# A change to a kernel

A Trainium2 kernel in Tile for eight cores. Each change is traced through the code before it is run; then its result is given, and at the end why.

## The inputs

From the reference program:

~~~python
D_MODEL = 1024
BATCH = 1
SEQ = 256
DEPTH = 2
CHUNK = 64
Q_BLOCK = 128
ROPE_THETA = 10000.0
RMS_EPS = 1e-6
D_FF = 2816
DA_HEADS = 4
DA_HEAD_DIM = 64
DA_V_DIM = 2 * DA_HEAD_DIM
DA_WIDTH = DA_HEADS * DA_V_DIM
ML_HEADS = 4
ML_QK_DIM = 64
ML_V_DIM = 128
ML_WIDTH = ML_HEADS * ML_V_DIM
ML_CONV = 4
ML_QK_COLS = 2 * ML_HEADS * ML_QK_DIM
MIX_WIDTH = DA_WIDTH + ML_WIDTH
COLS = (DA_HEADS * 2 * DA_HEAD_DIM, DA_HEADS * 2 * DA_HEAD_DIM, DA_WIDTH,
        ML_QK_COLS, ML_WIDTH, ML_WIDTH, 2 * ML_HEADS)
SPLIT_IDX = tuple(int(s) for s in np.cumsum(COLS)[:-1])
IN_COLS = int(sum(COLS))
kernel_name = 'hybrid_diffattn_mlstm_macaron'
_drawn_inputs = setup_float32
def setup_float32(seed: int = 0) -> dict:
    key = jax.random.key(0)
    ks = jax.random.split(key, 13)
    f32 = jnp.float32
    x = jax.random.normal(ks[0], (BATCH, SEQ, D_MODEL), f32)
    ffn_w_in = jax.random.normal(ks[1], (DEPTH, 2, D_MODEL, 2 * D_FF), f32) * D_MODEL ** -0.5
    ffn_w_out = jax.random.normal(ks[2], (DEPTH, 2, D_FF, D_MODEL), f32) * D_FF ** -0.5
    norm_gains = 1.0 + 0.05 * jax.random.normal(ks[3], (DEPTH, 6, D_MODEL), f32)
    mix_w_in = jax.random.normal(ks[4], (DEPTH, D_MODEL, IN_COLS), f32) * D_MODEL ** -0.5
    mix_w_out = jax.random.normal(ks[5], (DEPTH, MIX_WIDTH, D_MODEL), f32) * MIX_WIDTH ** -0.5
    da_lambda = 0.1 * jax.random.normal(ks[6], (DEPTH, 4, DA_HEAD_DIM), f32)
    da_subln_g = 1.0 + 0.05 * jax.random.normal(ks[7], (DEPTH, DA_V_DIM), f32)
    ml_conv_w = jax.random.normal(ks[8], (DEPTH, ML_CONV, ML_QK_COLS), f32) * ML_CONV ** -0.5
    ml_conv_b = 0.01 * jax.random.normal(ks[9], (DEPTH, ML_QK_COLS), f32)
    ml_gate_b = jnp.concatenate([
        0.1 * jax.random.normal(ks[10], (DEPTH, ML_HEADS), f32),
        jax.random.uniform(ks[11], (DEPTH, ML_HEADS), f32, minval=3.0, maxval=6.0)], axis=-1)
    ml_norm_g = 1.0 + 0.05 * jax.random.normal(ks[12], (DEPTH, ML_V_DIM), f32)
    return {'x': x, 'ffn_w_in': ffn_w_in, 'ffn_w_out': ffn_w_out, 'norm_gains': norm_gains,
            'mix_w_in': mix_w_in, 'mix_w_out': mix_w_out, 'da_lambda': da_lambda,
            'da_subln_g': da_subln_g, 'ml_conv_w': ml_conv_w, 'ml_conv_b': ml_conv_b,
            'ml_gate_b': ml_gate_b, 'ml_norm_g': ml_norm_g}
def setup_float32(seed=0):
    import zlib
    import numpy as np
    out = dict(_drawn_inputs(seed))
    spreads = {}
    factors = {'ml_conv_b': 7.249}
    for name, (base, spread) in spreads.items():
        noise = np.random.default_rng([zlib.crc32(name.encode()), seed]).standard_normal(out[name].shape)
        drawn = base * np.exp(spread * noise) if base else spread * noise
        out[name] = __import__('jax').numpy.asarray(drawn.astype(out[name].dtype))
    for name, factor in factors.items():
        out[name] = (out[name] * factor).astype(out[name].dtype)
    return out
def setup_inputs():
    return {k: jnp.asarray(v).astype(jnp.bfloat16) for k, v in setup_float32(0).items()}
~~~

## The kernel

This version passes the check below. Parts that the changes do not touch are left out, as marked.

~~~python
import math
import ml_dtypes
import numpy as np
import concourse.bass as bass
from concourse import mybir
BF = mybir.dt.bfloat16
F32 = mybir.dt.float32
AF = mybir.ActivationFunctionType
OP = mybir.AluOpType
AX = mybir.AxisListType
GROUPS = [list(range(8))]
NEG = -1e30
EPS = 1e-6
D, FF, SH = 1024, 2816, 352
HID = [(0, 128), (128, 128), (256, 96)]
class Checked:
    def __init__(self, tile, live):
        self.tile, self.live = tile, live
    def __getitem__(self, key):
        assert id(self) in self.live, "tile used after its slot was given away"
        return self.tile[key]
class Bank:
    def __init__(self, tile, banks, i):
        self.tile, self.banks, self.i = tile, banks, i
    def __getitem__(self, key):
        return self.tile[key]
    def __del__(self):
        self.banks.append(self.i)
class Driver:
    HOP = {"P": 200, "A": 150, "D": 130}
    def __init__(self, filler):
        self.filler = filler
        self.log = []
        self.free, self.events, self.threads, self.n, self.now = {}, {}, [], 0, 0
    def add(self, gen, ready=0, prio=0):
        self.n += 1
        t = dict(gen=gen, ready=ready, prio=prio, n=self.n, op=None, last=None)
        self.threads.append(t)
        self._next(t)
# ... lines 40 to 99 left out
def input_shard_spec():
    return {}
def _tables():
# ... lines 103 to 105 left out
    mean = np.full((128, 128), 1.0 / 1024, np.float32)
    causal = np.where(p[:, None] <= p[None, :], 0.0, NEG).astype(np.float32)
    one = np.ones((128, 128), np.float32)
    rot = np.zeros((128, 128), np.float32)
# ... lines 110 to 116 left out
    rope = np.stack([np.concatenate([cos * 0.125, cos], 0), np.concatenate([sin * 0.125, sin], 0)], 1)
# ... lines 118 to 123 left out
    sel[4:, 1] = -1.0
    return cb, rope.astype(np.float32), km.astype(bf), sel
def kernel(tc, ins, outs):
    nc = tc.nc
# ... lines 128 to 137 left out
    with (
# ... lines 139 to 142 left out
        tc.psum_pool(name="ps", bufs=1) as psp,
        tc.psum_pool(name="fill", bufs=1) as fillp,
        tc.manual_schedule(engines={mybir.EngineType.PE, mybir.EngineType.Activation, mybir.EngineType.DVE,
                                    mybir.EngineType.Pool}),
    ):
        cnt = [0]
        def K(shape, dt, name):
            return keep.tile(shape, dt, name=name)
        live = {}
        def rotating(pool, bufs, shape, dt, tag):
            cnt[0] += 1
            t = Checked(pool.tile(shape, dt, name=f"{tag}_{cnt[0]}", tag=tag), live.setdefault(tag, []))
            live[tag].append(id(t))
            del live[tag][:-bufs]
            return t
        def W(shape, dt, tag):
            return rotating(work, 2, shape, dt, tag)
        def W1(shape, dt, tag):
            return rotating(one, 1, shape, dt, tag)
        banks = list(range(7))
        def P(shape, dt=F32):
            yield "bank", banks
            cnt[0] += 1
            i = banks.pop(0)
            return Bank(psp.tile(shape, dt, name=f"ps_{cnt[0]}", tag=f"ps{i}"), banks, i)
        zero = keep.tile([128, 128], BF, name="zero")
        nc.vector.memset(zero[:], 0.0)
        idle = fillp.tile([128, 512], F32, name="idle")
        def filler(n):
            for _ in range(n):
                nc.tensor.matmul(idle[:, 0:128], lhsT=zero[:], rhs=zero[:], start=True, stop=True)
        V, S, G, T = nc.vector, nc.scalar, nc.gpsimd, nc.tensor
        issued = []
        anchor = [None]
        queue = []
        spent = [0]
        def dma(out, in_, window=2600):
            kb = math.prod(out.shape) * (4 if out.dtype == F32 else 2) / 1024
            if out.shape[-1] < 256:
                kb *= 2
            ins = nc.sync.dma_start(out=out, in_=in_).ins
            if anchor[0] is not None:
                tc.add_manual_dep(ins, anchor[0].name, mybir.DependencyInfo(
                    mybir.DependencyClass.Sync, mybir.DependencyReason.DATA), reason="behind an exchange")
            tot = kb
            for prev, size in reversed(issued):
                tot += size
                if tot > window:
                    tc.add_manual_dep(ins, prev.name, mybir.DependencyInfo(
                        mybir.DependencyClass.Sync, mybir.DependencyReason.DATA), reason="loads in flight")
                    break
            issued.append((ins, kb))
        epsc = K([128, 2], F32, "epsc")
        V.memset(epsc[:, 0:1], EPS)
        V.memset(epsc[:, 1:2], math.log(EPS))
        nc.scalar.preload_act_table_set("natural_log_exp_and_others")
        xs = [K([128, D], BF, f"xs{s}") for s in range(2)]
# ... lines 200 to 206 left out
        nc.scalar.dma_start(out=gr[98:100, :], in_=ins["ml_norm_g"][:, :])
        ident, mean, causal, oneb, rot = (cb[:, i * 128:(i + 1) * 128] for i in range(5))
        wg, wu, wo, wt, wn, wmo = {}, {}, {}, {}, {}, {}
        def later(us, *args):
            return us, lambda: dma(*args)
        def load_ffn_in(l, f, part=range(4), window=2600):
            todo = []
            for h in part:
                for nm, dst, off in (("g", wg, 0), ("u", wu, FF)):
                    def put(h=h, nm=nm, dst=dst, off=off):
                        t = rotating(ffw, 2, [128, 2, SH], BF, f"w{nm}{h}")
                        dst[l, f, h] = t
                        src = ins["ffn_w_in"][l, f, h * 256:(h + 1) * 256, bass.ds(pid * SH + off, SH)]
                        dma(t[:], src.rearrange("(k p) c -> p k c", p=128), window)
                    todo.append((0.55, put))
            return todo
        def load_ffn_out(l, f, window=2600):
            todo = []
            for i, (o, n) in enumerate(HID):
                def put(i=i, o=o, n=n):
                    t = rotating(ffw, 2, [128, D], BF, f"wo{i}")
                    wo[l, f, i] = t
                    dma(t[0:n, :], ins["ffn_w_out"][l, f, bass.ds(pid * SH + o, n), :], window)
                todo.append((0.75, put))
            return todo
        def load_mix_in(l):
# ... lines 233 to 236 left out
            todo = []
            def ld(dst, c0, width, parts):
                m = 8 // parts
                for i in range(parts):
                    src = w[i * m * 128:(i + 1) * m * 128, bass.ds(c0, width)].rearrange("(k p) c -> p k c", p=128)
                    todo.append(later(0.73, dst[:, i * m:(i + 1) * m, :], src))
# ... lines 243 to 250 left out
        def load_mix_out(l):
            todo = []
            for k in (4, 5, 6, 7, 0, 1, 2, 3):
                t = K([128, D], BF, f"wm{l}{k}")
                wmo[l, k] = t
                todo.append(later(0.75, t[:], ins["mix_w_out"][l, k * 128:(k + 1) * 128, :]))
            return todo
        def now(todo):
            for _, put in todo:
                put()
# ... lines 261 to 267 left out
        rope = K([128, 2, 256], F32, "rope")
        selc = K([128, 2], F32, "selc")
        lamb, cwt, cbr, gbx, wgx, wgc, qx, kx = [], [], [], [], [], [], [], []
        onef = K([128, 128], F32, "onef")
        V.memset(onef[:], 1.0)
        ulhs = K([128, 256], F32, "ulhs")
# ... lines 274 to 286 left out
        def put(out, in_):
            ins = nc.gpsimd.dma_start(out=out, in_=in_).ins
            tc.add_manual_dep(ins, first.name, mybir.DependencyInfo(
                mybir.DependencyClass.Sync, mybir.DependencyReason.DATA), reason="behind the first weights")
        wgc2 = K([128, 2, 8, 5], BF, "wgc2")
        for l in range(2):
            wgx.append(K([128, 8, 33], BF, f"wgx{l}"))
            V.memset(wgx[l][:], 0.0)
            wgc.append(wgc2[:, l])
            gbx.append(gbx2[:, l])
            cbr.append(cbr2[:, l])
            cwt.append(cw2[:, l])
# ... lines 299 to 301 left out
        def gates(l):
            put(out=wgc[l], in_=ins["mix_w_in"][l][:, bass.ds(ghead + 3072, 5)].rearrange("(k p) c -> p k c", p=128))
# ... lines 304 to 315 left out
        now(queue[:4])
        del queue[:4]
        dma(rope[:], rope_d[:, :, :])
        queue += load_mix_out(0)
        queue.append((0.6, lambda: dma(wgc[1], ins["mix_w_in"][1][:, bass.ds(head + 3072, 5)].rearrange("(k p) c -> p k c", p=128))))
# ... lines 321 to 328 left out
        QUOTA = [3, 0, 4, 7.5, 4.6, 0, 5.4, 0, 5.5, 0, 4.9, 0, 4.8, 0, 4.6, 99]
        def feed(k, marker):
            anchor[0] = marker
            room = QUOTA[k] if k < len(QUOTA) else 0
            while queue and (queue[0][0] <= room + 0.2):
                ns, put = queue.pop(0)
                put()
                room -= ns
        MM = 66
        gT = K([128, 100], F32, "gT")
        gH = K([128, 96], F32, "gH")
        res = [None, None]
        flip = [0, 0]
        def gain(l, i, t=gT):
            c = (l * 6 + i) * 8
            return t[:, c:c + 8]
        def bc(g, n):
            return g.unsqueeze(2).broadcast_to([128, 8, n])
        def r16(ap):
            return ap.rearrange("p (r t) -> p r t", t=16)
        def k16(ap):
            return ap.rearrange("p (k t) -> p k t", t=16)
        def rsqrt(src, shape, scale, tag):
            ln = W(shape, F32, tag + "l")
            yield "A", 158
            S.activation(ln[:], src, AF.Ln, scale=scale, bias=epsc[:, 0:1])
            r = W(shape, F32, tag + "r")
            yield "A", 100
            S.activation(r[:], ln[:], AF.Exp, scale=-0.5)
            return r
        def start_consts():
            yield "P", 200
            gp = yield from P([128, 100], BF)
            T.transpose(gp[:], gr[:], ident[0:100, 0:100])
            yield "D", 150
            V.tensor_copy(gT[:], gp[:])
            yield ("set", "gains")
            yield ("at", 7000)
            yield "D", 150
            V.tensor_scalar(gH[:], gT[:, 0:96], 0.5, None, OP.mult)
        def warm_up():
            yield ("at", 1500)
            yield "P", 0
        def own_residual():
            yield ("at", 13500)
            yield "P", 300
            op = yield from P([128, 8, 32], BF)
            for k in range(8):
                T.transpose(op[:, k, :], xo[:, k * 128:(k + 1) * 128], ident[0:32, 0:32])
            for s in range(2):
                t = W([128, 8, 16], F32, f"res{s}")
                yield "D", 200
                V.tensor_copy(t[:], op[:, :, s * 16:(s + 1) * 16])
                res[s] = t
        def first_norm(s):
            sq = W1([128, D], BF, f"part{s}")
            ss = W([128, 1], F32, "fss")
            yield "A", 1050
            S.activation(sq[:], xs[s][:], AF.Square, accum_out=ss[:])
            r = yield from rsqrt(ss[:], [128, 1], 1.0 / 1024, f"f{s}")
            xn = W([128, D], BF, f"rv{s}")
            yield "D", 600
            V.tensor_scalar(xn[:], xs[s][:], r[:], None, OP.mult)
            h = W([128, 8, 8, 16], BF, f"hT{s}")
            g = gain(0, 0)
            yield ("wait", "gains")
            for q in range(2):
                yield "P", 450
                tp = yield from P([128, 4, 128], BF)
                for k in range(4):
                    T.transpose(tp[:, k, :], xn[:, (q * 4 + k) * 128:(q * 4 + k + 1) * 128], ident)
                yield ("go", first_gain(s, q, h, tp, g), 0)
                del tp
            for q in range(2 * s):
                yield ("wait", ("h0", s, q))
            return h
        def first_gain(s, q, h, tp, g):
            if q == s:
                yield "D", 600
                V.tensor_tensor(h[:, :, q * 4:q * 4 + 4, :].rearrange("p r k t -> p k r t"),
                                tp[:].rearrange("p k (r t) -> p k r t", t=16),
                                g[:, q * 4:q * 4 + 4].unsqueeze(2).unsqueeze(3).broadcast_to([128, 4, 8, 16]), OP.mult)
            else:
                for k in range(4):
                    yield "A", 190
                    S.activation(h[:, :, q * 4 + k, :], r16(tp[:, k, :]), AF.Copy, scale=g[:, q * 4 + k:q * 4 + k + 1])
            yield ("set", ("h0", s, q))
        def exchange(dst, src, s, ns, **pat):
            yield "T", 460
            yield "X", ns
            with tc.collective(replica_groups=GROUPS, shared_outs=[dst], sems=1, stream=f"st{s}") as cc:
                (recv,) = cc.sems
                inc = cc.remote_dma_broadcast_einops(dst, src, remote_sem=recv, **pat)
                marker = cc.wait_inc(recv, inc, acquire=[dst])
            feed(spent[0], marker.ins)
            spent[0] += 1
            yield "T", 190
        def mm4(n):
            return n * MM
        def ffn(l, f, s, h):
            hid = []
# ... lines 430 to 471 left out
            for i, (o, n) in enumerate(HID):
                yield ("wait", (l, f, s, i))
                for q in range(2):
# ... lines 475 to 479 left out
                    if i == 2:
                        yield ("go", evac(part, dps[q], q * 2, (l, f, s, "e", q * 2)), -1)
                        yield ("go", evac(part, dps[q], q * 2 + 1, (l, f, s, "e", q * 2 + 1)), -1)
                        dps[q] = None
            for q in range(4):
# ... lines 485 to 487 left out
            H = yield from P([128, 128])
            for rr in range(2):
                yield "P", 4 * MM, -4
                for r in range(rr * 4, rr * 4 + 4):
                    T.matmul(H[:], lhsT=ident, rhs=rv[:, r, :], start=r == 0, stop=r == 7)
            return H
        def gate_up(gate, up, pr, n, ev):
            yield "D", 200
            V.tensor_copy(pr[0:n, :], up[0:n, :] if up else gate[0:n, 1, :])
            yield "D", 200
            V.tensor_tensor(pr[0:n, :], gate[0:n, :] if up else gate[0:n, 0, :], pr[0:n, :], OP.mult)
            yield ("set", ev)
        def silu_mul(gate, up, hd, n, ev):
            s, i = ev[2], ev[3]
            e = W1([128, 128], F32, f"se{s}{i}")
            pr = W1([128, 128], F32, f"sg{s}{i}")
            yield ("go", gate_up(gate, up, pr, n, ev + ("gu",)), 0)
            yield "A", 160
            S.activation(e[0:n, :], gate[0:n, :] if up else gate[0:n, 0, :], AF.Exp, scale=-1.0)
            del gate, up
            yield "A", 200
            S.activation(e[0:n, :], e[0:n, :], AF.Ln, bias=1.0)
            yield "A", 200
            S.activation(e[0:n, :], e[0:n, :], AF.Exp, scale=-1.0)
            yield ("wait", ev + ("gu",))
            yield "D", 200
            V.tensor_tensor(hd[0:n, :], e[0:n, :], pr[0:n, :], OP.mult)
            yield ("set", ev)
        def evac(part, dp, q, ev):
            o_ap = part[:, :, q * 2:q * 2 + 2, :].rearrange("p s k t -> p k s t")
            i_ap = dp[:, q % 2 * 2:q % 2 * 2 + 2, :].rearrange("p k (s t) -> p k s t", t=16)
            if q % 2 == 0:
                yield "A", 270
                S.activation(o_ap, i_ap, AF.Copy)
            else:
                yield "D", 340
                V.tensor_copy(o_ap, i_ap)
            yield ("set", ev)
        def colstat(s, sq, n=16):
            yield "P", 230, -4
            ms = idle[:, 128 + s * 64 + flip[s] * 32:128 + s * 64 + flip[s] * 32 + n]
            flip[s] ^= 1
            for k in range(8):
                T.matmul(ms, lhsT=mean, rhs=sq[:, k, :], start=k == 0, stop=k == 7)
            return ms
        def hg_of(H, hg, g, ev):
            yield "D", 200
            V.tensor_tensor(hg[:], k16(H[:]), bc(g, 16), OP.mult)
            yield ("set", ev)
        def post(l, s, H, gi, half, nxt):
            yield ("prio", 20 * (3 * l + {1: 0, 3: 1, 5: 2}[gi]) + s - 4)
            sq = W([128, 8, 16], BF, f"psq{s}")
            yield "A", 160
            S.activation(sq[:], k16(H[:]), AF.Square)
            hg = W([128, 8, 16], F32, f"hg{s}")
            yield ("go", hg_of(H, hg, gain(l, gi, gH if half else gT), (l, s, gi, "hg")), 0)
            del H
            ms = yield from colstat(s, sq)
            rs = yield from rsqrt(ms, [128, 16], 1.0, f"n{s}")
            t = W([128, 8, 16], F32, f"pt{s}")
            yield ("wait", (l, s, gi, "hg"))
            yield "D", 200
            V.tensor_tensor(t[:], hg[:], rs[:].unsqueeze(1).broadcast_to([128, 8, 16]), OP.mult)
            if nxt is None:
                fo = W([128, 2, 16, 4], BF, f"fo{s}")
                for j in range(2):
                    yield "D", 150
                    V.tensor_tensor(fo[:, j].rearrange("p t k -> p k t"), t[:, j::2, :], res[s][:, j::2, :], OP.add)
                return fo
            r = W([128, 8, 16], F32, f"res{s}")
            yield "D", 200
            V.tensor_tensor(r[:], t[:], res[s][:], OP.add)
            res[s] = r
            sq2 = W([128, 8, 16], BF, f"psq2{s}")
            yield "A", 200
            S.activation(sq2[:], r[:], AF.Square)
            xg = W([128, 8, 16], F32, f"xg{s}")
            yield ("go", xg_of(r, xg, gain(*nxt), (l, s, gi, "xg")), 0)
            ms2 = yield from colstat(s, sq2)
            rs2 = yield from rsqrt(ms2, [128, 16], 1.0, f"n{s}")
            hn = W([128, 8, 16], BF, f"hn{s}")
            yield ("wait", (l, s, gi, "xg"))
            yield "D", 200
            V.tensor_tensor(hn[:], xg[:], rs2[:].unsqueeze(1).broadcast_to([128, 8, 16]), OP.mult)
            h = W([128, 8, 8, 16], BF, f"hT{s}")
            yield from exchange(h[:].rearrange("p r k t -> p r (k t)"), hn[:].rearrange("p k t -> p (k t)"), s, 728,
                                repeat="R p f -> S p R f")
            return h
        def xg_of(r, xg, g, ev):
            yield "D", 200
            V.tensor_tensor(xg[:], r[:], bc(g, 16), OP.mult)
            yield ("set", ev)
        mc = {}
        def mix_consts(l, at):
# ... lines 582 to 587 left out
            yield "D", 200
            V.tensor_tensor(pr[:], lamb[l][:, 0:4:2, :], lamb[l][:, 1:4:2, :], OP.mult)
            sm = W([128, 2], F32, "lsm")
            yield "D", 200
# ... lines 592 to 599 left out
            yield "D", 100
            V.tensor_scalar(lam[:], lam[:], lam_init, selc[:, 1:2], OP.add, OP.mult)
            yield "D", 100
            V.tensor_tensor(coef[:], lam[:], selc[:, 0:1], OP.add)
# ... lines 604 to 607 left out
            for j in range(4):
                yield "D", 130
                V.tensor_scalar(dj[:, j, :], ident, cwf[:, j:j + 1], None, OP.mult)
            gs = K([128, 1], F32, f"gs{l}")
            yield "D", 100
            V.tensor_scalar(gs[:], gT[:, 96 + l:97 + l], 1.0 - lam_init, None, OP.mult)
            xc = K([128, 3 + 256], BF, f"xc{l}")
            for g, col in ((0, 32), (1, 0)):
                yield "D", 80
                V.tensor_copy(wgx[l][:, :, col:col + 1], wgc[l][:, :, 4 * g:4 * g + 1])
            yield "D", 200
            V.memset(xc[:, 0:3], 0.0)
            mqk = K([128, 2, 256], BF, f"mqk{l}")
            V.memset(mqk[64:128, :, :], 0.0)
            mc[l] = dict(
                coef=coef, dj=dj, gs=gs, xc=xc, mqk=mqk, mlg=gT[:, 98 + l:99 + l],
                v=K([128, 2, 256], BF, f"vv{l}"), sc=K([1, 2, 256], F32, f"scan{l}"), uc={},
            )
            yield ("set", ("mc", l))
        def mix_gate(l, s, pj, ev, out):
            c = mc[l]
            tk = slice(s * 128, (s + 1) * 128)
            gp = pj[0:33, 0, :]
            a = W([1, 128], F32, "ga")
            yield "A", 160
            S.activation(a[:], gp[0:1, :], AF.Abs)
            ig = W([1, 128], F32, "gi")
            yield "D", 200
            V.tensor_copy(ig[:], gp[32:33, :])
            e = W([1, 128], F32, "ge")
            yield "A", 160
            S.activation(e[:], a[:], AF.Exp, scale=-1.0)
            ln = W([1, 128], F32, "gl")
            yield "A", 160
            S.activation(ln[:], e[:], AF.Ln, bias=1.0)
            lf = W([1, 128], F32, "gf")
            yield "D", 200
            V.scalar_tensor_tensor(lf[:], gp[0:1, :], 0.0, ln[:], OP.min, OP.subtract)
            del pj
            sc = c["sc"]
            b0 = 0.0 if s == 0 else sc[:, 0, 127:128]
            m0 = 0.0 if s == 0 else sc[:, 1, 127:128]
            if s:
                yield ("wait", (l, 0, "scan"))
            yield "D", 350
            V.tensor_tensor_scan(sc[:, 0, tk], onef[0:1, :], lf[:], b0, OP.mult, OP.add)
            yield "D", 350
            V.tensor_tensor_scan(sc[:, 1, tk], lf[:], ig[:], m0, OP.add, OP.max)
            yield ("set", ev + ("scan",))
            yield "D", 200
            V.tensor_tensor(ulhs[0:1, tk], ig[:], sc[:, 0, tk], OP.subtract)
            nM = nMx[s]
            yield "D", 200
            V.tensor_tensor(nM[0:1, :], sc[:, 0, tk], sc[:, 1, tk], OP.subtract)
            ub = yield from P([128, 3, 128])
            yield ("go", mix_ucol(l, s, ev, sc[:, 1, tk], out, ub), 0)
            yield "P", (2 * s + 1) * 270 + 70, -2
            for j in range(s + 1):
                T.matmul(ub[:, j, :], lhsT=onef[:], rhs=nM[:], start=True, stop=j < s)
            T.matmul(ub[:, s, :], lhsT=ident, rhs=causal, start=False, stop=True)
            ee = W([128, s + 1, 128], F32, f"ee{s}")
            yield ("wait", ev + ("uc",))
            yield ("wait", (l, 0, "uc"))
            for j in range(s + 1):
                yield "A", 180
                S.activation(ee[:, j, :], ub[:, j, :], AF.Exp, bias=c["uc"][j][:])
            out["ee"] = ee
            yield ("set", ev + ("ee",))
        def mix_ucol(l, s, ev, m, out, ub):
            c = mc[l]
            yield "P", 80, -2
            up = idle[:, 384 + s:385 + s]
            T.matmul(up, lhsT=ulhs[:, s * 128:(s + 1) * 128], rhs=onef[:, 0:1], start=True, stop=True)
            uc = W([128, 1], F32, f"uc{s}")
            yield "A", 100
            S.activation(uc[:], up, AF.Copy)
            c["uc"][s] = uc
            yield ("set", ev + ("uc",))
            fr = frx[s]
            yield "A", 160
            S.activation(fr[0:1, :], m, AF.Exp, scale=-2.0, bias=epsc[0:1, 1:2])
            yield "P", MM
            T.matmul(ub[:, 2, :], lhsT=oneb, rhs=fr[:], start=True, stop=True)
            out["fl"] = ub
            yield ("set", ev + ("fl",))
        def mix_o(l, s, h, ev, out):
            pr = 20 * (3 * l + 1) + s
            c = mc[l]
            hk = W1([128, 8, 128], BF, f"part{s}")
            yield "D", 340
            V.tensor_copy(hk[:].rearrange("p k (r t) -> p r k t", t=16), h[:])
            no = yield from P([128, 3, 128])
            n1 = no[:, 0:2, :].rearrange("p j t -> p (j t)")
            for kk in range(4):
                yield "P", 4 * MM, pr + 5
                for k in range(kk * 2, kk * 2 + 2):
                    T.matmul(n1, lhsT=hk[:, k, :], rhs=wn[l][:, k, 0:256], start=k == 0, stop=k == 7)
            yield "A", 270
            S.activation(c["v"][:, s, :], n1, AF.Copy)
            yield ("set", ev + ("v",))
            mo = no[:, 2, :]
            for kk in range(2):
                yield "P", 4 * MM, pr + 5
                for k in range(kk * 4, kk * 4 + 4):
                    T.matmul(r16(mo), lhsT=wn[l][:, k, 256:384], rhs=h[:, :, k, :], start=k == 0, stop=k == 7)
            so = W([128, 128], F32, "so")
            yield "A", 160
            S.activation(so[:], mo, AF.Exp, scale=-1.0)
            del no
            yield "A", 200
            S.activation(so[:], so[:], AF.Ln, bias=1.0)
            sg = W([128, 128], F32, "sg")
            yield "A", 200
            S.activation(sg[:], so[:], AF.Exp, scale=-1.0)
            out["sg"] = sg
            yield ("set", ev + ("sg",))
        def mix_ml(l, s, pj, ev, out, snd):
            c = mc[l]
            nb = s + 1
            tk = slice(s * 128, (s + 1) * 128)
            xc = c["xc"]
            yield "A", 160
            S.activation(xc[:, 3 + s * 128:3 + (s + 1) * 128], pj[:, 1, :], AF.Copy)
            del pj
            yield ("set", ev + ("xc",))
            yield ("wait", (l, 0, "xc"))
            sm = yield from P([128, 3, 128])
            cv = sm[:, 2, :]
            yield "P", 5 * MM
            for j in range(4):
                T.matmul(cv, lhsT=c["dj"][:, j, :], rhs=xc[:, s * 128 + j:s * 128 + j + 128], start=j == 0, stop=False)
            T.matmul(cv, lhsT=cbr[l].rearrange("p g c -> p (g c)"), rhs=oneb, start=False, stop=True)
            ce = W([128, 128], F32, "ce")
            yield "A", 160
            S.activation(ce[:], cv, AF.Exp, scale=-1.0)
            yield "A", 200
            S.activation(ce[:], ce[:], AF.Ln, bias=1.0)
            cr = W([128, 128], F32, "cr")
            yield "A", 200
            S.activation(cr[:], ce[:], AF.Exp, scale=-1.0)
            mqk = c["mqk"]
            mt = W([128, 128], BF, "mt")
            yield "D", 200
            V.tensor_tensor(mt[:], cr[:], cv, OP.mult)
            for g in range(2):
                yield "D", 70
                V.tensor_copy(mqk[0:64, g, tk], mt[g * 64:(g + 1) * 64, :])
            yield ("set", ev + ("mqk",))
            yield ("wait", (l, 0, "mqk"))
            yield "P", nb * MM
            for j in range(nb):
                T.matmul(sm[:, j, :], lhsT=mqk[:, 1, j * 128:(j + 1) * 128], rhs=mqk[:, 0, tk], start=True, stop=True)
            yield ("wait", ev + ("ee",))
            ww = W([128, nb, 128], BF, f"ww{s}")
            yield "D", 200 * nb
            V.scalar_tensor_tensor(ww[:], sm[:, 0:nb, :], 0.125, out["ee"][:], OP.mult, OP.mult)
            del sm
            yield ("wait", ev + ("v",))
            yield ("wait", (l, 0, "v"))
# ... lines 767 to 770 left out
            for j in range(nb):
                T.matmul(nd[:, 1, :], lhsT=oneb, rhs=ww[:, j, :], start=j == 0, stop=j == s)
            sq = W([128, 128], BF, "zsq")
            yield "A", 160
            S.activation(sq[:], nd[:, 0, :], AF.Square)
            d2 = W([128, 128], F32, "zd2")
            yield "A", 160
            S.activation(d2[:], nd[:, 1, :], AF.Square)
            yield ("wait", ev + ("fl",))
            yield ("wait", ev + ("sg",))
            yield "P", MM
            T.matmul(nd[:, 2, :], lhsT=mean, rhs=sq[:], start=True, stop=True)
            yield "D", 200
            V.scalar_tensor_tensor(d2[:], d2[:], EPS, out.pop("fl")[:, 2, :], OP.mult, OP.max)
            yield "D", 200
            V.scalar_tensor_tensor(d2[:], nd[:, 2, :], 8.0, d2[:], OP.mult, OP.add)
            yield "A", 200
            S.activation(d2[:], d2[:], AF.Ln)
            za = W([128, 128], F32, "za")
            yield "D", 200
            V.scalar_tensor_tensor(za[:], nd[:, 0, :], c["mlg"], out["sg"][:], OP.mult, OP.mult)
            yield "A", 200
            S.activation(d2[:], d2[:], AF.Exp, scale=-0.5)
            yield "D", 200
            V.tensor_tensor(snd[:, :, 1, :], r16(za[:]), r16(d2[:]), OP.mult)
            yield ("set", ev + ("ml",))
        def rope_cos(t1, pj, tk, ev):
            yield "D", 200
            V.tensor_tensor(t1[:], pj[:, 2, :], rope[:, 0, tk], OP.mult)
            yield ("set", ev)
        def mix_da(l, s, pj, ev, snd):
            c = mc[l]
            nb = s + 1
            nk = nb * 128
            tk = slice(s * 128, (s + 1) * 128)
            pb = W([128, 128], BF, f"pb{s}")
            yield "A", 160
            S.activation(pb[:], pj[:, 2, :], AF.Copy)
            t1 = W([128, 128], F32, "rt1")
            yield ("go", rope_cos(t1, pj, tk, ev + ("cos",)), 0)
            yield "P", MM
            T.matmul(pj[:, 3, :], lhsT=rot, rhs=pb[:], start=True, stop=True)
            t2 = W([128, 128], F32, "rt2")
            yield "D", 200
            V.tensor_tensor(t2[:], pj[:, 3, :], rope[:, 1, tk], OP.mult)
            del pj
            yield ("wait", ev + ("cos",))
            yield "D", 200
            V.tensor_tensor(qx[l][0:64, tk], t1[0:64, :], t2[0:64, :], OP.add)
            yield "D", 200
            V.tensor_tensor(kx[l][0:64, tk], t1[64:128, :], t2[64:128, :], OP.add)
            yield ("set", ev + ("kx",))
            yield ("wait", (l, 0, "kx"))
            yield "P", nb * MM
            bank = yield from P([128, 4, 128])
            sd = bank[:, 0:nb, :].rearrange("p j t -> p (j t)")
            T.matmul(sd, lhsT=qx[l][:, tk], rhs=kx[l][:, 0:nk], start=True, stop=True)
            nm = W([128, 1], F32, "nm")
            yield "D", 200 * nb
            V.tensor_reduce(nm[:], sd, AX.X, OP.max, negate=True)
            pe = W([128, nk], BF, f"pe{s}")
            sl = W([128, 1], F32, "sl")
            yield "A", 100 + 160 * nb
            S.activation(pe[:], sd, AF.Exp, bias=nm[:], accum_out=sl[:])
            rl = W([128, 1], F32, "rl")
            yield "D", 80
            V.reciprocal(rl[:], sl[:])
            dg = W([128, 128], BF, "dg")
            yield "D", 200
            V.tensor_scalar(dg[:], ident, rl[:], c["coef"][:], OP.mult, OP.mult)
            yield "P", nb * MM
            tpd = bank[:, 2:2 + nb, :]
            for j in range(nb):
                T.matmul(tpd[:, j, :], lhsT=pe[:, j * 128:(j + 1) * 128], rhs=dg[:], start=True, stop=True)
            pT = W([128, nb, 128], BF, f"pT{s}")
            yield "A", 30 + 130 * nb
            S.activation(pT[:], tpd, AF.Copy)
            yield ("wait", ev + ("v",))
            yield ("wait", (l, 0, "v"))
            yield "P", nb * MM
            oT = bank[:, 0, :]
            for j in range(nb):
                T.matmul(oT, lhsT=c["v"][:, j, 0:128], rhs=pT[:, j, :], start=j == 0, stop=j == s)
            yield "A", 160
            S.activation(snd[:, :, 0, :], r16(oT), AF.Copy)
            yield ("set", ev + ("da",))
        def mixer(l, s, h):
            c = mc[l]
            ev = (l, s)
            out = {}
            yield ("prio", 20 * (3 * l + 1) + s)
            snd = W([128, 8, 2, 16], BF, f"snd{s}")
            pj = yield from P([128, 4, 128])
            for kk in range(2):
                yield "P", 4 * MM
                for k in range(kk * 4, kk * 4 + 4):
                    T.matmul(r16(pj[0:33, 0, :]), lhsT=wgx[l][:, k, :], rhs=h[:, :, k, :], start=k == 0, stop=False)
            T.matmul(pj[0:33, 0, :], lhsT=gbx[l], rhs=oneb, start=False, stop=True)
            yield ("go", mix_gate(l, s, pj, ev, out), 0)
            for i, c0, th in ((1, 128, mix_ml(l, s, pj, ev, out, snd)), (2, 0, mix_da(l, s, pj, ev, snd))):
                for kk in range(2):
                    yield "P", 4 * MM
                    for k in range(kk * 4, kk * 4 + 4):
                        T.matmul(r16(pj[:, i, :]), lhsT=wt[l][:, k, c0:c0 + 128], rhs=h[:, :, k, :], start=k == 0, stop=k == 7)
                yield ("go", th, 0)
            del pj, th
            yield ("go", mix_o(l, s, h, ev, out), 0)
            yield ("wait", ev + ("ml",))
            yield ("wait", ev + ("da",))
            yield ("set", ev + ("snd",))
            rc = W([128, 8, 2, 16], BF, f"rc{s}")
            yield from exchange(rc[:].rearrange("p r a t -> p r (a t)"), snd[:].rearrange("p r a t -> p r (a t)"), s, 182,
                                rearrange="R p S f -> S p R f")
            o = W([128, 4, 16], F32, f"oo{s}")
            yield "D", 140
            V.tensor_tensor(o[:], rc[:, 0:4, 0, :], rc[:, 4:8, 0, :], OP.add)
            osq = W([128, 4, 16], BF, f"osq{s}")
            yield "A", 130
            S.activation(osq[:], o[:], AF.Square)
            H = yield from P([128, 128])
            om = idle[:, 256 + s * 64:320 + s * 64]
            yield ("go", w_out_ml(l, s, rc, H), 3)
            yield "P", 50, -4
            T.matmul(om, lhsT=mean, rhs=osq[:].rearrange("p n t -> p (n t)"), start=True, stop=True)
            ors = yield from rsqrt(om, [128, 64], 8.0, f"o{s}")
            yy = W([128, 4, 16], BF, f"yy{s}")
            yield "D", 200
            V.scalar_tensor_tensor(yy[:], o[:], c["gs"][:], ors[:].rearrange("p (n t) -> p n t", t=16), OP.mult, OP.mult)
            yield ("wait", (l, s, "wml"))
            for d in range(8):
                if d % 4 == 0:
                    yield "P", 440, -2
                for k in range(4):
                    T.matmul(H[:, d * 16:(d + 1) * 16], lhsT=wmo[l, k][:, d * 128:(d + 1) * 128], rhs=yy[:, k, :],
                             start=False, stop=d == 7 and k == 3)
            return H
        def w_out_ml(l, s, rc, H):
            for d in range(8):
                if d % 4 == 0:
                    yield "P", 440, -1
                for k in range(4):
                    T.matmul(H[:, d * 16:(d + 1) * 16], lhsT=wmo[l, 4 + k][:, d * 128:(d + 1) * 128],
                             rhs=rc[:, k, 1, :], start=d == 0 and k == 0, stop=False)
            yield ("set", (l, s, "wml"))
        def finish(s, fo):
            tp = yield from P([64, 2, 128], BF)
            yield "P", 150
            for j in range(2):
                T.transpose(tp[:, j, :], fo[:, j].rearrange("p t k -> p (t k)"), ident)
            ft = W([64, 256], BF, f"ft{s}")
            yield "D", 330
            V.tensor_copy(ft[:], tp[:].rearrange("p j d -> p (j d)"))
            fin = W([64, 8, 256], BF, f"rv{s}")
            yield from exchange(fin[:], ft[:], s, 728, repeat="R p f -> S p R f")
            dst = out[0, s * 128:(s + 1) * 128, :].rearrange("(r t) (k d) -> (t k) r d", t=16, d=256)
            nc.sync.dma_start(out=dst, in_=fin[:])
        def stream(s):
            yield ("at", 2900 + 5300 * s)
            h = yield from first_norm(s)
            for l in range(2):
                H = yield from ffn(l, 0, s, h)
                h = yield from post(l, s, H, 1, True, (l, 2))
                yield ("wait", ("mc", l))
                H = yield from mixer(l, s, h)
                h = yield from post(l, s, H, 3, False, (l, 4))
                H = yield from ffn(l, 1, s, h)
                yield ("set", f"rep{l + 1}{'' if s else 'a'}")
                h = yield from post(l, s, H, 5, True, (1, 0) if l == 0 else None)
            yield from finish(s, h)
        drv = Driver(filler)
# ... lines 941 to 950 left out
~~~

## The check

Each version is built for the chip and then run in the instruction-level simulator with its race detector on. The run must end, and the outputs must be finite and agree with the reference within bounds. A version can fail by a data race, a semaphore race, a deadlock, NaN or inf, wrong values, a read of memory that it has not written, or a refusal by the build. The simulator fills memory that was never written with NaN and refuses most reads of bytes that still belong to an earlier tile. Tile gives a tile its slot at its first write; tiles of one tag take their slots in the order in which the code first writes them, while other ready work may be reordered; a deadlock over slots is found when the kernel is built.

## Change 1, to the kernel above

~~~diff
--- before.py
+++ after.py
@@ -167,7 +167,10 @@
             return Bank(psp.tile(shape, dt, name=f"ps_{cnt[0]}", tag=f"ps{i}"), banks, i)
         zero = keep.tile([128, 128], BF, name="zero")
         nc.vector.memset(zero[:], 0.0)
-        idle = fillp.tile([128, 512], F32, name="idle")
+        idle = fillp.tile([128, 128], F32, name="idle")
+        stat = [fillp.tile([128, 64], F32, name=f"stat{s}") for s in range(2)]
+        omp = [fillp.tile([128, 64], F32, name=f"om{s}") for s in range(2)]
+        upp = [fillp.tile([128, 2], F32, name=f"up{s}") for s in range(2)]
         def filler(n):
             for _ in range(n):
                 nc.tensor.matmul(idle[:, 0:128], lhsT=zero[:], rhs=zero[:], start=True, stop=True)
@@ -525,7 +528,7 @@
             yield ("set", ev)
         def colstat(s, sq, n=16):
             yield "P", 230, -4
-            ms = idle[:, 128 + s * 64 + flip[s] * 32:128 + s * 64 + flip[s] * 32 + n]
+            ms = stat[s][:, flip[s] * 32:flip[s] * 32 + n]
             flip[s] ^= 1
             for k in range(8):
                 T.matmul(ms, lhsT=mean, rhs=sq[:, k, :], start=k == 0, stop=k == 7)
@@ -627,7 +630,7 @@
         def mix_gate(l, s, pj, ev, out):
             c = mc[l]
             tk = slice(s * 128, (s + 1) * 128)
-            gp = pj[0:33, 0, :]
+            gp = pj[:]
             a = W([1, 128], F32, "ga")
             yield "A", 160
             S.activation(a[:], gp[0:1, :], AF.Abs)
@@ -676,7 +679,7 @@
         def mix_ucol(l, s, ev, m, out, ub):
             c = mc[l]
             yield "P", 80, -2
-            up = idle[:, 384 + s:385 + s]
+            up = upp[s][:, 0:1]
             T.matmul(up, lhsT=ulhs[:, s * 128:(s + 1) * 128], rhs=onef[:, 0:1], start=True, stop=True)
             uc = W([128, 1], F32, f"uc{s}")
             yield "A", 100
@@ -696,7 +699,7 @@
             hk = W1([128, 8, 128], BF, f"part{s}")
             yield "D", 340
             V.tensor_copy(hk[:].rearrange("p k (r t) -> p r k t", t=16), h[:])
-            no = yield from P([128, 3, 128])
+            no = yield from P([128, 2, 128])
             n1 = no[:, 0:2, :].rearrange("p j t -> p (j t)")
             for kk in range(4):
                 yield "P", 4 * MM, pr + 5
@@ -705,7 +708,9 @@
             yield "A", 270
             S.activation(c["v"][:, s, :], n1, AF.Copy)
             yield ("set", ev + ("v",))
-            mo = no[:, 2, :]
+            del no
+            no = yield from P([128, 128])
+            mo = no[:]
             for kk in range(2):
                 yield "P", 4 * MM, pr + 5
                 for k in range(kk * 4, kk * 4 + 4):
@@ -727,7 +732,7 @@
             tk = slice(s * 128, (s + 1) * 128)
             xc = c["xc"]
             yield "A", 160
-            S.activation(xc[:, 3 + s * 128:3 + (s + 1) * 128], pj[:, 1, :], AF.Copy)
+            S.activation(xc[:, 3 + s * 128:3 + (s + 1) * 128], pj[:], AF.Copy)
             del pj
             yield ("set", ev + ("xc",))
             yield ("wait", (l, 0, "xc"))
@@ -796,7 +801,7 @@
             yield ("set", ev + ("ml",))
         def rope_cos(t1, pj, tk, ev):
             yield "D", 200
-            V.tensor_tensor(t1[:], pj[:, 2, :], rope[:, 0, tk], OP.mult)
+            V.tensor_tensor(t1[:], pj[:], rope[:, 0, tk], OP.mult)
             yield ("set", ev)
         def mix_da(l, s, pj, ev, snd):
             c = mc[l]
@@ -805,15 +810,16 @@
             tk = slice(s * 128, (s + 1) * 128)
             pb = W([128, 128], BF, f"pb{s}")
             yield "A", 160
-            S.activation(pb[:], pj[:, 2, :], AF.Copy)
+            S.activation(pb[:], pj[:], AF.Copy)
             t1 = W([128, 128], F32, "rt1")
             yield ("go", rope_cos(t1, pj, tk, ev + ("cos",)), 0)
             yield "P", MM
-            T.matmul(pj[:, 3, :], lhsT=rot, rhs=pb[:], start=True, stop=True)
+            p2 = yield from P([128, 128])
+            T.matmul(p2[:], lhsT=rot, rhs=pb[:], start=True, stop=True)
             t2 = W([128, 128], F32, "rt2")
             yield "D", 200
-            V.tensor_tensor(t2[:], pj[:, 3, :], rope[:, 1, tk], OP.mult)
-            del pj
+            V.tensor_tensor(t2[:], p2[:], rope[:, 1, tk], OP.mult)
+            del pj, p2
             yield ("wait", ev + ("cos",))
             yield "D", 200
             V.tensor_tensor(qx[l][0:64, tk], t1[0:64, :], t2[0:64, :], OP.add)
@@ -860,20 +866,21 @@
             out = {}
             yield ("prio", 20 * (3 * l + 1) + s)
             snd = W([128, 8, 2, 16], BF, f"snd{s}")
-            pj = yield from P([128, 4, 128])
+            pj = yield from P([33, 128])
             for kk in range(2):
                 yield "P", 4 * MM
                 for k in range(kk * 4, kk * 4 + 4):
-                    T.matmul(r16(pj[0:33, 0, :]), lhsT=wgx[l][:, k, :], rhs=h[:, :, k, :], start=k == 0, stop=False)
-            T.matmul(pj[0:33, 0, :], lhsT=gbx[l], rhs=oneb, start=False, stop=True)
+                    T.matmul(r16(pj[:]), lhsT=wgx[l][:, k, :], rhs=h[:, :, k, :], start=k == 0, stop=False)
+            T.matmul(pj[:], lhsT=gbx[l], rhs=oneb, start=False, stop=True)
             yield ("go", mix_gate(l, s, pj, ev, out), 0)
-            for i, c0, th in ((1, 128, mix_ml(l, s, pj, ev, out, snd)), (2, 0, mix_da(l, s, pj, ev, snd))):
+            for c0 in (128, 0):
+                pj = yield from P([128, 128])
                 for kk in range(2):
                     yield "P", 4 * MM
                     for k in range(kk * 4, kk * 4 + 4):
-                        T.matmul(r16(pj[:, i, :]), lhsT=wt[l][:, k, c0:c0 + 128], rhs=h[:, :, k, :], start=k == 0, stop=k == 7)
-                yield ("go", th, 0)
-            del pj, th
+                        T.matmul(r16(pj[:]), lhsT=wt[l][:, k, c0:c0 + 128], rhs=h[:, :, k, :], start=k == 0, stop=k == 7)
+                yield ("go", mix_ml(l, s, pj, ev, out, snd) if c0 else mix_da(l, s, pj, ev, snd), 0)
+            del pj
             yield ("go", mix_o(l, s, h, ev, out), 0)
             yield ("wait", ev + ("ml",))
             yield ("wait", ev + ("da",))
@@ -888,7 +895,7 @@
             yield "A", 130
             S.activation(osq[:], o[:], AF.Square)
             H = yield from P([128, 128])
-            om = idle[:, 256 + s * 64:320 + s * 64]
+            om = omp[s][:]
             yield ("go", w_out_ml(l, s, rc, H), 3)
             yield "P", 50, -4
             T.matmul(om, lhsT=mean, rhs=osq[:].rearrange("p n t -> p (n t)"), start=True, stop=True)
~~~

### Trace

1. Hunks in order:
   - `idle` shrinks to [128,128] F32. Six tiles join `fillp`: `stat0/1` [128,64], `om0/1` [128,64], `up0/1` [128,2], all F32.
   - `colstat` writes `stat[s]` columns `flip*32 .. +n`.
   - `mix_gate` reads `pj[:]`.
   - `mix_ucol` writes `upp[s][:, 0:1]`.
   - `mix_o` takes a [128,2,128] bank, deletes it, then takes a [128,128] bank for `mo`.
   - `mix_ml`, `rope_cos` and `mix_da` read `pj[:]`; the rope rotation goes to a new bank `p2`.
   - `mixer` takes three banks in turn: [33,128], then [128,128] twice.
   - `om` becomes `omp[s][:]`.
   - No semaphore is named in any hunk; pool tags `ps0..ps6` are unchanged.

2. PSUM capacity. The Trainium skill's PSUM page gives 8 banks of 2 KiB per partition. `banks = list(range(7))` and `tag=f"ps{i}"` with `bufs=1` make seven tags in `psp`. `mix_da` still asks for `P([128, 4, 128])`, 4*128*4 = 2048 bytes, a full bank for any index it draws. The old `idle` was 512*4 = 2048 bytes, the eighth bank. So the earlier version used 7 + 1 = 8 banks, with nothing left over.

3. What do the new `fillp` tiles cost? Raw bytes per partition: `idle` 512, `stat` 2*256 = 512, `omp` 2*256 = 512, `upp` 2*8 = 16; the sum is 1552, below 2048. By raw bytes they would fit the one bank that `idle` left. But Tile pads a PSUM tile to one bank, and two live tiles never share a bank. Each of the seven tiles is a separate `fillp.tile(...)` call with its own `name`, so the padded cost is 7 banks. Together with `psp` that is 7 + 7 = 14 banks against 8.

4. Could the seven share slots? `fillp` has `bufs=1` and no `tag` is given. If the tag follows the given name, as the many `keep.tile(shape, dt, name=name)` tiles in `K` require in order to live together, there are seven distinct tags. If the pairs were instead tagged by the variable (`stat`, `omp`, `upp`), there would be four tags, 7 + 4 = 11 banks, still above 8. Either reading overfills PSUM. Only an allocator that packs small PSUM tiles into one bank would take them.

5. If they were packed, would the matmul groups stay intact? Filler runs `start=True` on `idle`, which clears the written-bits of the whole bank on the quadrants it writes. `colstat` issues its eight matmuls with no yield between k=0 and k=7, so no other thread's start falls between them; `om` and `up` are single matmuls with `start=True, stop=True`. The bits harm nothing there. A PE write to one tile beside an ACT read of another in the same bank would be a bank conflict unless ordered; under padding this cannot arise.

6. `colstat` indices: `flip[s]` is 0 or 1, so columns 0:16 or 32:48 of 64. In bounds, and written at k=0 before `rsqrt` reads them. `om` is [128,64], with a moving operand of 4*16 = 64 columns: shapes match. `upp[s][:, 0:1]` is written by one matmul with one moving column, then read by `S.activation(uc[:], up, AF.Copy)`. All three have their writer before their reader.

7. `mix_gate`: `pj` is [33,128], so `gp[0:1, :]` and `gp[32:33, :]` both exist. `r16(pj[:])` splits 128 columns into 8 by 16, matching `h[:, :, k, :]`. The group starts at k=0 and is stopped by the `gbx` matmul. `wgx[l][:, k, :]` has 33 columns, which agrees with 33 output partitions.

8. `mixer` loop: with `c0 = 128`, `mix_ml` is created with the current `pj`; with `c0 = 0`, `mix_da` is created with the next. The old bank may be returned when `pj` is rebound, but the spawned generator holds its own reference until its `del pj`, so `Bank.__del__` runs no earlier than that. `rope_cos` likewise holds `pj` until it ends. `mix_ml`'s copy reads `pj[:]`, the columns written by that trip. Contents agree with the old `pj[:, 1, :]` and `pj[:, 2, :]`.

9. `p2`: the matmul has `start=True, stop=True` over 128 columns, and its read by `V.tensor_tensor` follows. `rope[:, 1, tk]` is in SBUF and `p2` is the only PSUM input, within the limit of one PSUM tensor input for VectorE. Legal.

10. `mix_o`: `n1` spans 256 columns of the [128,2,128] tile, read by the Copy into `c["v"]` before `del no`. But `n1 = no[:, 0:2, :]...` is an access pattern, not the `Bank`, so the index goes back at `del no`. The next tile with that tag is ordered behind the Copy by its release. `mo` then starts afresh in its own bank.

11. Could the extra bank requests block the driver? Take `sm`, `ub`, `nd` and `bank` held by stream 0 and `sm`, `ub`, `bank` by stream 1: seven, while `mo` of stream 0 wants one. `mix_da` waits for `v`, already set before `mo` is asked for, so its `bank` is freed after `snd` is written. That state drains. `Driver.run` and lines 767 to 770 are left out, so every schedule cannot be checked; no printed line shows a cycle.

12. Weighing: shapes, operands and writer order of the split tiles hold up. The fault met first is space: seven `fillp` tiles at a bank each beside seven `psp` tags, 14 (or at the fewest 11) banks for 8. That depends on no schedule and would arise when the pools are laid out at build. The remaining doubt is whether the builder packs the 1552 raw bytes into one bank after all, in which case the rest reads as correct. The forecast is that the build will refuse the kernel for lack of PSUM.

Verdict before the run: the build refuses it (chance of passing: 17 in 100).

### Result

The version was refused by the build.

~~~text
ValueError: Not enough space for pool "fill" with 14 kb per partition, max_allocated=0 in MemoryType.PSUM. There was 1 banks left
Pool allocated at kernel.py:177
~~~

## Trying a fix

Step 3 found this: the 14 kb of pool "fill" are its seven tiles at one padded 2 KiB bank each, and "1 banks left" is what `ps0` to `ps6` leave. The repair keeps `stat`, `omp` and `upp`, as disjoint slices of one `idle` bank.

~~~diff
--- before.py
+++ after.py
@@ -168,8 +168,8 @@
         zero = keep.tile([128, 128], BF, name="zero")
         nc.vector.memset(zero[:], 0.0)
-        idle = fillp.tile([128, 128], F32, name="idle")
-        stat = [fillp.tile([128, 64], F32, name=f"stat{s}") for s in range(2)]
-        omp = [fillp.tile([128, 64], F32, name=f"om{s}") for s in range(2)]
-        upp = [fillp.tile([128, 2], F32, name=f"up{s}") for s in range(2)]
+        idle = fillp.tile([128, 512], F32, name="idle")
+        stat = [idle[:, 128 + s * 64:192 + s * 64] for s in range(2)]
+        omp = [idle[:, 256 + s * 64:320 + s * 64] for s in range(2)]
+        upp = [idle[:, 384 + s * 2:386 + s * 2] for s in range(2)]
         def filler(n):
             for _ in range(n):
~~~

`fill` now needs one bank, and 7 + 1 = 8 fit. The slices end at column 388 of 512 and do not overlap. The risk is the first fault's shadow: `mixer` asks for three banks and `mix_da` for `p2`. In the mixer, blocked threads of one stream seem to hold at most three banks, for instance `ub`, `nd` and `bank`, so two streams there hold at most six of seven. The left-out `Driver.run` and feed timing leave some doubt. Chance of passing: 84 in 100.

The patched version passed the check.

The run confirms the space count and that the split `pj`, `p2` and `mo` banks pass together; it tested none of them alone, and the patched version was not run on a chip. The patch cures the fault for the check, but gives up separate banks for `idle`, `stat`, `omp` and `upp`. "`mixer` asks for three banks" omits `H`, its fourth request. The three-bank hold rests partly on left-out lines 767 to 770, where `nd` is likely taken.

## Why change 1 failed

The deciding rule is Tile's: every PSUM tile is padded to whole banks, at least one, and a pool with `bufs=1` and without shared tags pays that for each tile, however few bytes it holds. Before the change the filler, the statistics and the two small products were column ranges of one `idle` tile, so the pool never paid for more than one bank.

On a chip. The build refuses this version, so no program exists and nothing reaches a chip.

The trace in hindsight. The forecast was right, and step 3 decided it.

Step 11 is false in "`sm`, `ub`, `nd` and `bank` held by stream 0": `mix_ml` runs `del sm` before its first printed use of `nd`, and no earlier printed line takes `nd`, so the two are likely not held together there. The count of seven for that state then falls to six. The patched version ran to its end with the extra bank requests, so they did not block the driver in its schedule.

Step 4's four-tag reading was a guess, which the pool size in the message rules out. Step 12's doubt about packing is settled: the builder does not pack.

To carry over. When a PSUM tile that served several purposes is split into separate tiles, count at least one whole bank for each slot, that is for each tag and each of its `bufs`, not bytes, and add the banks that the other PSUM pools already hold against 8.
